# A change to a kernel

A Trainium2 kernel in Tile. Each change is traced through the code before it is run; then its result is given, and at the end why.

## The inputs

From the reference program:

~~~python
D_MODEL = 1024
BATCH = 1
SEQ = 256
DEPTH = 2
CHUNK = 64
Q_BLOCK = 128
HEAD_DIM = 64
N_HEADS_TOTAL = D_MODEL // HEAD_DIM
N_HEADS_B = N_HEADS_TOTAL // 4
N_HEADS_A = (N_HEADS_TOTAL - N_HEADS_B) // 2
N_HEADS_C = N_HEADS_TOTAL - N_HEADS_A - N_HEADS_B
DIFF_QK_DIM = HEAD_DIM // 2
DIFF_V_DIM = HEAD_DIM
WIDTH_A = N_HEADS_A * HEAD_DIM
WIDTH_B = N_HEADS_B * DIFF_V_DIM
WIDTH_C = N_HEADS_C * HEAD_DIM
B_QK_WIDTH = N_HEADS_B * 2 * DIFF_QK_DIM
D_MIX = WIDTH_A + WIDTH_B + WIDTH_C
IN_COLS = 3 * WIDTH_A + 2 * B_QK_WIDTH + WIDTH_B + 3 * WIDTH_C
LEFT_CHUNKS = 8
BAND = (LEFT_CHUNKS + 1) * CHUNK
REL_CLIP = 128
D_FF = 2816
NORM_EPS = 1e-6
NEG_INF = -1e30
FFN_RESIDUAL_WEIGHT = 0.5
kernel_name = "hybrid_chunk_causal_hymba_encoder"
_drawn_inputs = setup_inputs
def setup_inputs(seed: int = 0) -> dict:
    key = jax.random.key(seed)
    ks = jax.random.split(key, 32)
    f32 = jnp.float32
    def nrm(k, shape, scale):
        return jax.random.normal(k, shape, f32) * scale
    def gain(k, shape):
        return 1.0 + 0.05 * jax.random.normal(k, shape, f32)
    L = DEPTH
    return {
        "x": jax.random.normal(ks[0], (BATCH, SEQ, D_MODEL), f32),
        "ffn1_pre_g": gain(ks[1], (L, D_MODEL)),
        "ffn1_w_gate": nrm(ks[2], (L, D_MODEL, D_FF), D_MODEL ** -0.5),
        "ffn1_w_up": nrm(ks[3], (L, D_MODEL, D_FF), D_MODEL ** -0.5),
        "ffn1_w_down": nrm(ks[4], (L, D_FF, D_MODEL), D_FF ** -0.5),
        "ffn1_post_g": gain(ks[5], (L, D_MODEL)),
        "mix_pre_g": gain(ks[6], (L, D_MODEL)),
        "w_in": nrm(ks[7], (L, D_MODEL, IN_COLS), D_MODEL ** -0.5),
        "rel_bias": nrm(ks[8], (L, N_HEADS_A, 2 * REL_CLIP + 1), 0.2),
        "diff_lambda_q1": nrm(ks[9], (L, DIFF_QK_DIM), 0.1),
        "diff_lambda_k1": nrm(ks[10], (L, DIFF_QK_DIM), 0.1),
        "diff_lambda_q2": nrm(ks[11], (L, DIFF_QK_DIM), 0.1),
        "diff_lambda_k2": nrm(ks[12], (L, DIFF_QK_DIM), 0.1),
        "diff_subln_g": gain(ks[13], (L, DIFF_V_DIM)),
        "w_out": nrm(ks[14], (L, D_MIX, D_MODEL), D_MIX ** -0.5),
        "mix_post_g": gain(ks[15], (L, D_MODEL)),
        "ffn2_pre_g": gain(ks[16], (L, D_MODEL)),
        "ffn2_w_gate": nrm(ks[17], (L, D_MODEL, D_FF), D_MODEL ** -0.5),
        "ffn2_w_up": nrm(ks[18], (L, D_MODEL, D_FF), D_MODEL ** -0.5),
        "ffn2_w_down": nrm(ks[19], (L, D_FF, D_MODEL), D_FF ** -0.5),
        "ffn2_post_g": gain(ks[20], (L, D_MODEL)),
    }
def setup_inputs(seed=0):
    import zlib
    import numpy as np
    out = dict(_drawn_inputs(seed))
    spreads = {}
    factors = {'diff_lambda_q1': 3.978, 'diff_lambda_k1': 8.0}
    for name, (base, spread) in spreads.items():
        noise = np.random.default_rng([zlib.crc32(name.encode()), seed]).standard_normal(out[name].shape)
        drawn = base * np.exp(spread * noise) if base else spread * noise
        out[name] = __import__('jax').numpy.asarray(drawn.astype(out[name].dtype))
    for name, factor in factors.items():
        out[name] = (out[name] * factor).astype(out[name].dtype)
    return out
~~~

## The kernel

This version passes the check below.

~~~python
import math
from contextlib import ExitStack
import concourse.bass as bass
import concourse.tile as tile
from concourse import mybir
from concourse._compat import with_exitstack
from concourse.masks import make_identity
F32 = mybir.dt.float32
F32R = mybir.dt.float32r
BF16 = mybir.dt.bfloat16
AF = mybir.ActivationFunctionType
ALU = mybir.AluOpType
AX = mybir.AxisListType
P = 128
SEQ = 256
D = 1024
KT = D // P
DFF = 2816
KF = DFF // P
DEPTH = 2
CLIP = 128
NH_A, NH_B, NH_C = 6, 4, 6
QA, KA, VA = 0, 384, 768
QB, KB, VB = 1152, 1408, 1664
QC, KC, VC = 1920, 2304, 2688
YA, YB, YC = 0, 384, 640
EPS = 1e-6
NEG = -1e30
BIG = 1e30
CH = 1152
NRAW = 4
NSPLIT = 9
TA = 4
class Stream:
    def __init__(self, nc, raw_pool, split_pool):
        self.nc, self.raw_pool, self.split_pool = nc, raw_pool, split_pool
        self.src, self.raw, self.parts = [], {}, {}
        self.loaded = self.cut = self.used = self.piece = 0
    def add(self, ap, kt, n):
        self.src.append((ap, kt, n))
    def load(self):
        i = self.loaded
        if i >= len(self.src):
            return
        ap, kt, n = self.src[i]
        raw = self.raw_pool.tile([P, CH], F32, tag="raw", name=f"raw{i}")
        self.nc.sync.dma_start(raw[:, : kt * n].rearrange("p (k n) -> p k n", n=n), ap)
        self.raw[i] = raw
        self.loaded += 1
    def ahead(self, pieces):
        for _ in range(pieces):
            i = self.cut
            if i >= len(self.src) or i >= self.used + NSPLIT:
                return
            _, kt, n = self.src[i]
            m = kt * n
            if self.piece == 0:
                self.hi = self.split_pool.tile([P, CH], F32R, tag="whi", name=f"whi{i}")
                self.lo = self.split_pool.tile([P, CH], F32R, tag="wlo", name=f"wlo{i}")
            a, b = ((0, m // 2), (m // 2, m))[self.piece]
            raw = self.raw[i]
            self.nc.scalar.copy(self.hi[:, a:b], raw[:, a:b])
            self.nc.vector.tensor_sub(self.lo[:, a:b], raw[:, a:b], self.hi.bitcast(F32)[:, a:b])
            self.piece += 1
            if self.piece == 2:
                self.parts[i] = (
                    self.hi[:, :m].rearrange("p (k n) -> p k n", n=n),
                    self.lo[:, :m].rearrange("p (k n) -> p k n", n=n),
                )
                self.raw.pop(i)
                self.cut, self.piece = i + 1, 0
                self.load()
    def get(self, i):
        return self.parts[i]
    def done(self, n=1):
        for _ in range(n):
            self.parts.pop(self.used)
            self.used += 1
@with_exitstack
def trunk_kernel(
    ctx: ExitStack,
    tc: tile.TileContext,
    x, f1_pre, f1_gate, f1_up, f1_down, f1_post,
    m_pre, w_in, rel_map, lq1, lk1, lq2, lk2, sub_g, w_out, m_post,
    f2_pre, f2_gate, f2_up, f2_down, f2_post,
    out,
):
    nc = tc.nc
    ctx.enter_context(tc.manual_schedule())
    const = ctx.enter_context(tc.tile_pool(name="const", bufs=1))
    raw_pool = ctx.enter_context(tc.tile_pool(name="raw_pool", bufs=NRAW))
    split_pool = ctx.enter_context(tc.tile_pool(name="split_pool", bufs=NSPLIT))
    act = ctx.enter_context(tc.tile_pool(name="act", bufs=1))
    work = ctx.enter_context(tc.tile_pool(name="work", bufs=2))
    small = ctx.enter_context(tc.tile_pool(name="small", bufs=4))
    psum = ctx.enter_context(tc.tile_pool(name="psum", bufs=4, space=bass.MemoryType.PSUM))
    xs = const.tile([P, 2, D], F32, name="xs")
    x_t = x.rearrange("b (t p) d -> (b p) t d", p=P)
    nc.sync.dma_start(xs[:, 0, :512], x_t[:, 0, :512])
    nc.scalar.dma_start(xs[:, 0, 512:], x_t[:, 0, 512:])
    def row_bcast(ap2d, row, n):
        return ap2d[row : row + 1, :n].broadcast_to([P, n])
    norms = []
    for l in range(DEPTH):
        norms += [(f1_pre, f1_post, l), (m_pre, m_post, l), (f2_pre, f2_post, l)]
    pre_tiles, post_tiles = {}, {}
    def load_pre(i):
        if i < len(norms):
            pre_tiles[i] = work.tile([P, D], F32, tag="gpre", name=f"gpre{i}", bufs=1)
            nc.gpsimd.dma_start(pre_tiles[i], row_bcast(norms[i][0], norms[i][2], D))
    def load_post(i):
        if i < len(norms):
            post_tiles[i] = work.tile([P, D], F32, tag="gpost", name=f"gpost{i}", bufs=1)
            nc.gpsimd.dma_start(post_tiles[i], row_bcast(norms[i][1], norms[i][2], D))
    pre_tiles[0] = work.tile([P, D], F32, tag="gpre", name="gpre0", bufs=1)
    nc.scalar.dma_start(pre_tiles[0], row_bcast(f1_pre, 0, D))
    nc.sync.dma_start(xs[:, 1, :], x_t[:, 1, :])
    ident = const.tile([P, P], F32, name="ident")
    make_identity(nc, ident)
    mhalf = const.tile([P, 4], F32, name="mhalf")
    nc.gpsimd.memset(mhalf, -0.5)
    stream = Stream(nc, raw_pool, split_pool)
    def rows(ap, l, k0, k1, c0, c1):
        return ap[l, k0 * P : k1 * P, c0:c1].rearrange("(k p) n -> p k n", p=P)
    def plan_ffn(gate, up, down, l):
        g = {}
        for key, ap, c0 in (("g", gate, 0), ("u", up, 0), ("g", gate, 1), ("u", up, 1)):
            for h in range(2):
                stream.add(rows(ap, l, 4 * h, 4 * h + 4, c0 * 256, c0 * 256 + 256), 4, 256)
        for f in range(4, KF, 2):
            for ap in (gate, up):
                for j in range(2):
                    c = (f + j) * P
                    stream.add(rows(ap, l, 0, KT, c, c + P), KT, P)
        for k in range(KF):
            stream.add(rows(down, l, k, k + 1, 0, D), 1, D)
    V_CUTS = ((0, 3), (3, 6), (6, 8))
    QK_TILES = (
        [c for j in range(3) for c in (QC + j * P, KC + j * P)]
        + [c for j in range(2) for c in (QB + j * P, KB + j * P)]
        + [c for j in range(3) for c in (QA + j * P, KA + j * P)]
    )
    OUT_ORDER = [5, 6, 7, 3, 4, 0, 1, 2]
    def plan_mix(l):
        for c in (VC, VA):
            for k0, k1 in V_CUTS:
                stream.add(rows(w_in, l, k0, k1, c, c + 384), k1 - k0, 384)
        for h in range(2):
            stream.add(rows(w_in, l, 4 * h, 4 * h + 4, VB, VB + 256), 4, 256)
        for c in QK_TILES:
            stream.add(rows(w_in, l, 0, KT, c, c + P), KT, P)
        for k in OUT_ORDER:
            stream.add(rows(w_out, l, k, k + 1, 0, D), 1, D)
    for l in range(DEPTH):
        plan_ffn(f1_gate, f1_up, f1_down, l)
        plan_mix(l)
        plan_ffn(f2_gate, f2_up, f2_down, l)
    for _ in range(NRAW):
        stream.load()
    negmask = const.tile([P, P], F32, name="negmask")
    tri = const.tile([P, P], F32, name="tri")
    ones = const.tile([P, P], F32, name="ones")
    nc.gpsimd.memset(ones, 1.0)
    nc.gpsimd.memset(negmask, 0.0)
    nc.gpsimd.affine_select(out=negmask, in_=negmask, compare_op=ALU.is_gt, fill=NEG, base=0,
                            pattern=[[1, P]], channel_multiplier=-1)
    nc.gpsimd.affine_select(out=tri, in_=ones, compare_op=ALU.is_ge, fill=0.0, base=0,
                            pattern=[[-1, P]], channel_multiplier=1)
    def rstd_of(v, width, name):
        r = small.tile([P, 4], F32, tag="r", name=f"r_{name}")
        nc.gpsimd.tensor_tensor(r[:, :width], v, mhalf[:, :width], ALU.pow)
        return r
    def halves_mean(ss, name):
        v = small.tile([P, 1], F32, tag="v", name=f"v_{name}")
        nc.vector.tensor_scalar(v, ss[:, 0:1], ss[:, 1:2], EPS, ALU.add, ALU.add)
        return v
    HALVES = (slice(0, 512), slice(512, 1024))
    ROOT = 1.0 / 32.0
    def mean_square(src, ss, h, nm):
        junk = work.tile([P, 512], BF16, tag="junk", name=f"junk_{nm}_{h}", bufs=1)
        nc.scalar.activation(junk, src, AF.Square, scale=ROOT, accum_out=ss[:, h : h + 1])
    def split_copy(hi, lo, src):
        nc.scalar.copy(hi, src)
        nc.vector.tensor_sub(lo, src, hi.bitcast(F32))
    class Norm:
        def __init__(self, i, t):
            self.i, self.t, self.nm = i, t, f"{i}_{t}"
        def post(self, banks, weight, slack=lambda k: None, last=None):
            i, t, nm = self.i - 1, self.t, "post" + self.nm
            ss = small.tile([P, 4], F32, tag="ss", name=f"ss_{nm}")
            fg = work.tile([P, D], F32, tag="fg", name=f"fg_{nm}", bufs=1)
            for h in range(2):
                mean_square(banks[h], ss, h, nm)
                nc.vector.scalar_tensor_tensor(fg[:, HALVES[h]], banks[h], weight, post_tiles[i][:, HALVES[h]],
                                               ALU.mult, ALU.mult)
            r = rstd_of(halves_mean(ss, nm), 1, nm)
            slack(0)
            if last is None:
                self.begin_pre()
            for h in range(2):
                nc.vector.scalar_tensor_tensor(xs[:, t, HALVES[h]], fg[:, HALVES[h]], r[:, 0:1],
                                               xs[:, t, HALVES[h]], ALU.mult, ALU.add)
                if last is None:
                    self.half_pre(h)
                else:
                    last(t, h)
            if last is None:
                self.end_pre()
                slack(1)
        def begin_pre(self):
            self.ss = small.tile([P, 4], F32, tag="ss", name=f"sp_{self.nm}")
            self.xg = work.tile([P, D], F32, tag="xg", name=f"xg_{self.nm}", bufs=1)
        def half_pre(self, h):
            t, sl = self.t, HALVES[h]
            mean_square(xs[:, t, sl], self.ss, h, "pre" + self.nm)
            eng = nc.gpsimd if h == 0 else nc.vector
            eng.tensor_mul(self.xg[:, sl], xs[:, t, sl], pre_tiles[self.i][:, sl])
        def end_pre(self):
            self.r = rstd_of(halves_mean(self.ss, "pre" + self.nm), 1, "pre" + self.nm)
        def turn(self, xT):
            xTh, xTl = xT
            t, xg = self.t, self.xg
            nc.vector.tensor_scalar(xg[:, :512], xg[:, :512], self.r[:, 0:1], None, ALU.mult)
            nc.scalar.activation(xg[:, 512:], xg[:, 512:], AF.Copy, scale=self.r[:, 0:1])
            for h in range(2):
                pt = psum.tile([P, 4, P], F32, tag="rot", name=f"pt_{self.nm}_{h}")
                for k in range(4):
                    c = h * 512 + k * P
                    nc.tensor.transpose(pt[:, k, :], xg[:, c : c + P], ident)
                split_copy(xTh[:, 4 * h : 4 * h + 4, t * P : t * P + P],
                           xTl[:, 4 * h : 4 * h + 4, t * P : t * P + P], pt)
    def mm3(ps, ah, al, bh, bl, first, last):
        nc.tensor.matmul(ps, lhsT=ah, rhs=bh, start=first, stop=False)
        nc.tensor.matmul(ps, lhsT=ah, rhs=bl, start=False, stop=False)
        nc.tensor.matmul(ps, lhsT=al, rhs=bh, start=False, stop=last)
    def tokens_out(ps, xTh, xTl, chunks, t):
        k, total = 0, sum(stream.src[c][1] for c in chunks)
        ts = slice(t * P, t * P + P)
        for c in chunks:
            wh, wl = stream.get(c)
            for j in range(stream.src[c][1]):
                mm3(ps, xTh[:, k, ts], xTl[:, k, ts], wh[:, j, :], wl[:, j, :], k == 0, k == total - 1)
                k += 1
    def cols_out(ps, xTh, xTl, c):
        wh, wl = stream.get(c)
        for k in range(KT):
            mm3(ps, wh[:, k, :], wl[:, k, :], xTh[:, k, :], xTl[:, k, :], k == 0, k == KT - 1)
    def down(i, aTh, aTl, order, tail, weight, early):
        n, c0 = len(order), stream.used
        banks = [[psum.tile([P, 512], F32, tag="acc", name=f"acc{i}_{t}_{h}") for h in range(2)] for t in range(2)]
        def one(j, t):
            wh, wl = stream.get(c0 + j)
            k = order[j]
            ts = slice(t * P, t * P + P)
            for h in range(2):
                mm3(banks[t][h], aTh[:, k, ts], aTl[:, k, ts], wh[:, 0, HALVES[h]], wl[:, 0, HALVES[h]],
                    j == 0, j == n - 1)
        for j in range(n - tail):
            one(j, 0)
            one(j, 1)
            stream.done()
            early(j, 0)
            stream.ahead(6)
        for j in range(n - tail, n):
            one(j, 0)
            early(j, 0)
        if i + 1 == 3 * DEPTH:
            def store(t, h):
                nc.sync.dma_start(out_t[:, t, HALVES[h]], xs[:, t, HALVES[h]])
            for t in range(2):
                Norm(i + 1, t).post(banks[t], weight, last=store)
                if t == 0:
                    for j in range(n - tail, n):
                        one(j, 1)
                        stream.done()
            return None
        n0, n1 = Norm(i + 1, 0), Norm(i + 1, 1)
        n0.post(banks[0], weight)
        for j in range(n - tail, n - 1):
            one(j, 1)
            stream.done()
        xT = new_xT(i + 1)
        n0.turn(xT)
        one(n - 1, 1)
        stream.done()
        stream.ahead(4)
        n1.post(banks[1], weight, slack=lambda k: stream.ahead(2))
        load_post(i + 1)
        return xT, lambda: n1.turn(xT)
    def new_xT(i):
        return (
            act.tile([P, KT, SEQ], F32R, tag="xTh", name=f"xTh{i}"),
            act.tile([P, KT, SEQ], F32R, tag="xTl", name=f"xTl{i}"),
        )
    def ffn(i, xT, turn1):
        xTh, xTl = xT
        c = stream.used
        hTh = act.tile([P, KF, SEQ], F32R, tag="bigh", name=f"hTh{i}")
        hTl = act.tile([P, KF, SEQ], F32R, tag="bigl", name=f"hTl{i}")
        pairs = [[c, c + 1], [c + 2, c + 3], [c + 4, c + 5], [c + 6, c + 7]]
        def gate(p, t):
            pg = psum.tile([P, 256], F32, tag="rot", name=f"pg{i}_{p}_{t}")
            tokens_out(pg, xTh, xTl, pairs[2 * p], t)
            sg = work.tile([P, 512], F32, tag="ta", bufs=TA, name=f"sgt{i}_{p}_{t}")
            nc.scalar.activation(sg[:, :256], pg, AF.Silu)
            return sg
        def up(sg, p, t):
            pu = psum.tile([P, 256], F32, tag="rot", name=f"pu{i}_{p}_{t}")
            tokens_out(pu, xTh, xTl, pairs[2 * p + 1], t)
            h = work.tile([P, 512], F32, tag="tb", bufs=TA, name=f"ht{i}_{p}_{t}")
            nc.vector.tensor_mul(h[:, :256], sg[:, :256], pu)
            return h
        def token_close(h, p, t):
            pt = psum.tile([P, 2, P], F32, tag="rot", name=f"pth{i}_{p}_{t}")
            for j in range(2):
                nc.tensor.transpose(pt[:, j, :], h[:, j * P : j * P + P], ident)
            split_copy(hTh[:, 2 * p : 2 * p + 2, t * P : t * P + P],
                       hTl[:, 2 * p : 2 * p + 2, t * P : t * P + P], pt)
        sg00 = gate(0, 0)
        stream.ahead(1)
        h00 = up(sg00, 0, 0)
        sg10 = gate(1, 0)
        turn1()
        token_close(h00, 0, 0)
        stream.ahead(2)
        sg01 = gate(0, 1)
        stream.done(2)
        stream.ahead(4)
        h01 = up(sg01, 0, 1)
        stream.done(2)
        stream.ahead(4)
        sg11 = gate(1, 1)
        stream.done(2)
        stream.ahead(4)
        token_close(h01, 0, 1)
        h10 = up(sg10, 1, 0)
        h11 = up(sg11, 1, 1)
        stream.done(2)
        stream.ahead(4)
        token_close(h10, 1, 0)
        load_pre(i + 1)
        closing = [(h11, 1, 1)]
        for f in range(4, KF, 2):
            cc = stream.used
            pg = psum.tile([P, 2, SEQ], F32, tag="rot", name=f"pg{i}_{f}")
            for j in range(2):
                cols_out(pg[:, j, :], xTh, xTl, cc + j)
            while closing:
                token_close(*closing.pop())
            sg = work.tile([P, 512], F32, tag="ta", bufs=TA, name=f"sg{i}_{f}")
            nc.scalar.activation(sg, pg.rearrange("p a b -> p (a b)"), AF.Silu)
            stream.done(2)
            stream.ahead(6)
            pu = psum.tile([P, 2, SEQ], F32, tag="rot", name=f"pu{i}_{f}")
            for j in range(2):
                cols_out(pu[:, j, :], xTh, xTl, cc + 2 + j)
            h = work.tile([P, 512], F32, tag="tb", bufs=TA, name=f"h{i}_{f}")
            nc.vector.tensor_mul(h, sg, pu.rearrange("p a b -> p (a b)"))
            hv = h.rearrange("p (a b) -> p a b", a=2)
            split_copy(hTh[:, f : f + 2, :], hTl[:, f : f + 2, :], hv)
            stream.done(2)
            stream.ahead(6)
        return down(i, hTh, hTl, list(range(KF)), 6, 0.5, lambda j, k: None)
    def mix(i, l, xT, turn1):
        xTh, xTl = xT
        lam_init = 0.8 - 0.6 * math.exp(-0.3 * l)
        big = act.tile([P, KF, SEQ], F32, tag="bigh", name=f"big{l}")
        qkT = big[:, :16, :]
        vyb = act.tile([P, 4 * D + NH_A * SEQ], F32, tag="bigl", name=f"vyb{l}")
        v = vyb[:, : 2 * D].rearrange("p (t d) -> p t d", t=2)
        y = vyb[:, 2 * D : 4 * D].rearrange("p (t d) -> p t d", t=2)
        c = stream.used
        vgroups = [(YC, [c, c + 1, c + 2], 384, "acc"), (YA, [c + 3, c + 4, c + 5], 384, "acc"),
                   (YB, [c + 6, c + 7], 256, "rot")]
        def values(g, t):
            y0, chunks, n, tag = vgroups[g]
            pv = psum.tile([P, 512], F32, tag=tag, name=f"pv{l}_{g}_{t}")
            tokens_out(pv[:, :n], xTh, xTl, chunks, t)
            (nc.scalar.copy if g != 1 else nc.vector.tensor_copy)(v[:, t, y0 : y0 + n], pv[:, :n])
        values(0, 0)
        stream.ahead(2)
        values(1, 0)
        turn1()
        stream.ahead(2)
        nc.scalar.preload_act_table_set("natural_log_exp_and_others")
        values(0, 1)
        stream.done(3)
        stream.ahead(6)
        values(1, 1)
        stream.done(3)
        stream.ahead(6)
        values(2, 0)
        values(2, 1)
        stream.done(2)
        stream.ahead(6)
        alibi, dist, dneg = big[:, 16 : 16 + NH_B, :], big[:, 20, :], big[:, 21, :]
        nc.gpsimd.iota(dist, pattern=[[-1, SEQ]], base=P, channel_multiplier=1,
                       allow_small_or_imprecise_dtypes=True)
        nc.vector.scalar_tensor_tensor(dneg, dist, -1.0, dist, ALU.mult, ALU.min)
        for h in range(NH_B):
            slope = 2.0 ** (-8.0 * (h + 1) / NH_B)
            nc.gpsimd.tensor_scalar(out=alibi[:, h, :], in0=dneg, scalar1=slope, scalar2=None, op0=ALU.mult)
        nc.gpsimd.memset(alibi[0:64, :, 192:256], NEG)
        biasA = vyb[:, 4 * D :].rearrange("p (h s) -> p h s", h=NH_A)
        nc.gpsimd.dma_start(biasA, rel_map[l])
        nc.gpsimd.memset(biasA[0:64, :, 192:256], NEG)
        lt = work.tile([P, 512], F32, tag="tc", bufs=2, name=f"lt{l}")
        lv = lt[:, :128].rearrange("p (a b) -> p a b", b=32)
        for j, ap in enumerate((lq1, lk1, lq2, lk2)):
            nc.gpsimd.dma_start(lv[:, j, :], row_bcast(ap, l, 32))
        gsub = small.tile([P, 64], F32, tag="gsub", name=f"gsub{l}", bufs=1)
        nc.gpsimd.dma_start(gsub, row_bcast(sub_g, l, 64))
        lp = lt[:, 128:192].rearrange("p (a b) -> p a b", b=32)
        ls = small.tile([P, 4], F32, tag="ls", name=f"ls{l}", bufs=1)
        for m in range(2):
            nc.vector.tensor_mul(lp[:, m, :], lv[:, 2 * m, :], lv[:, 2 * m + 1, :])
        nc.vector.tensor_reduce(ls[:, 0:2], lp, AX.X, ALU.add)
        nc.scalar.activation(ls[:, 2:4], ls[:, 0:2], AF.Exp)
        nlam = small.tile([P, 1], F32, tag="nlam", name=f"nlam{l}", bufs=1)
        nc.vector.tensor_sub(nlam, ls[:, 3:4], ls[:, 2:3])
        nc.vector.tensor_scalar(nlam, nlam, -lam_init, None, ALU.add)
        nc.vector.tensor_scalar(gsub, gsub, 1.0 - lam_init, None, ALU.mult)
        load_pre(i + 1)
        def project(f):
            pp = psum.tile([P, SEQ], F32, tag="rot", name=f"pp{l}_{f}")
            cols_out(pp, xTh, xTl, stream.used)
            if f % 2 == 0:
                nc.scalar.activation(qkT[:, f, :], pp, AF.Copy, scale=(32 ** -0.5 if 6 <= f < 10 else 0.125))
            else:
                nc.scalar.copy(qkT[:, f, :], pp)
        def head_c(h):
            nm = f"c{l}_{h}"
            fq, fk, b = 2 * (h // 2), 2 * (h // 2) + 1, 64 * (h % 2)
            q, k = qkT[b : b + 64, fq, :], qkT[b : b + 64, fk, :]
            s = psum.tile([P, 384], F32, tag="acc", name=f"s_{nm}")
            nc.tensor.matmul(s[:, 0:256], lhsT=k[:, 0:P], rhs=q, start=True, stop=True)
            nc.tensor.matmul(s[:, 256:384], lhsT=k[:, P:SEQ], rhs=q[:, P:SEQ], start=True, stop=True)
            z = work.tile([P, 512], F32, tag="ta", bufs=TA, name=f"z_{nm}")[:, :384]
            zv = z.rearrange("p (a b) -> p a b", b=P)
            sv = s.rearrange("p (a b) -> p a b", b=P)
            nc.vector.tensor_add(zv[:, 0:3:2, :], sv[:, 0:3:2, :], negmask.unsqueeze(1).broadcast_to([P, 2, P]))
            nc.vector.tensor_copy(zv[:, 1, :], sv[:, 1, :])
            e = work.tile([P, 512], F32, tag="tb", bufs=TA, name=f"e_{nm}")[:, :384]
            nc.scalar.activation(e, z, AF.Abs)
            nc.scalar.activation(e, e, AF.Exp, scale=-1.0)
            nc.scalar.activation(e, e, AF.Ln, bias=1.0)
            sp = work.tile([P, 512], F32, tag="tc", bufs=2, name=f"sp_{nm}")[:, :384]
            nc.vector.scalar_tensor_tensor(sp, z, 0.0, e, ALU.max, ALU.add)
            yield
            u = psum.tile([P, 384], F32, tag="acc", name=f"u_{nm}")
            nc.tensor.matmul(u[:, 0:P], lhsT=tri, rhs=sp[:, 0:P], start=True, stop=True)
            nc.tensor.matmul(u[:, P:256], lhsT=tri, rhs=sp[:, P:256], start=True, stop=False)
            nc.tensor.matmul(u[:, P:256], lhsT=ones, rhs=sp[:, 256:384], start=False, stop=True)
            nc.tensor.matmul(u[:, 256:384], lhsT=tri, rhs=sp[:, 256:384], start=True, stop=True)
            nc.vector.tensor_sub(z, z, u)
            nc.scalar.activation(e, z, AF.Exp)
            yield
            o = psum.tile([P, 2, 64], F32, tag="acc", name=f"o_{nm}")
            vs = slice(YC + 64 * h, YC + 64 * h + 64)
            nc.tensor.matmul(o[:, 0, :], lhsT=e[:, 0:P], rhs=v[:, 0, vs], start=True, stop=True)
            nc.tensor.matmul(o[:, 1, :], lhsT=e[:, P:256], rhs=v[:, 0, vs], start=True, stop=False)
            nc.tensor.matmul(o[:, 1, :], lhsT=e[:, 256:384], rhs=v[:, 1, vs], start=False, stop=True)
            nc.scalar.copy(y[:, :, vs], o)
            yield
        def soft(nm, s, bias, tag):
            p = work.tile([P, 512], F32, tag=tag, bufs=TA, name=f"p_{nm}")[:, :384]
            st = small.tile([P, 4], F32, tag="st" + tag, name=f"st_{nm}")
            for t, (a, b) in enumerate(((0, P), (P, 384))):
                nc.vector.tensor_add(p[:, a:b], s[:, a:b], bias[:, SEQ - (b - a) : SEQ])
                nc.vector.tensor_reduce(st[:, t : t + 1], p[:, a:b], AX.X, ALU.max, negate=True)
                nc.scalar.activation(p[:, a:b], p[:, a:b], AF.Exp, bias=st[:, t : t + 1],
                                     accum_out=st[:, 2 + t : 3 + t])
            return p, st
        def weighted(nm, p, vs, tag):
            pT = psum.tile([P, 3, P], F32, tag=tag, name=f"pT_{nm}")
            for j in range(3):
                nc.tensor.transpose(pT[:, j, :], p[:, j * P : j * P + P], ident)
            w = work.tile([P, 4, P], F32, tag="tc", bufs=2, name=f"wT_{nm}")[:, :3, :]
            nc.scalar.copy(w, pT)
            yield
            o = psum.tile([P, 2, 64], F32, tag=tag, name=f"o_{nm}")
            nc.tensor.matmul(o[:, 0, :], lhsT=w[:, 0, :], rhs=v[:, 0, vs], start=True, stop=True)
            nc.tensor.matmul(o[:, 1, :], lhsT=w[:, 1, :], rhs=v[:, 0, vs], start=True, stop=False)
            nc.tensor.matmul(o[:, 1, :], lhsT=w[:, 2, :], rhs=v[:, 1, vs], start=False, stop=True)
            yield o
        def scores(nm, q, k, tag):
            s = psum.tile([P, 384], F32, tag=tag, name=f"s_{nm}")
            nc.tensor.matmul(s[:, 0:P], lhsT=q[:, 0:P], rhs=k[:, 0:P], start=True, stop=True)
            nc.tensor.matmul(s[:, P:384], lhsT=q[:, P:SEQ], rhs=k, start=True, stop=True)
            return s
        def head_b(h):
            fq, fk = 6 + 2 * (h // 2), 7 + 2 * (h // 2)
            ps = []
            for m in range(2):
                b = 64 * (h % 2) + 32 * m
                s = scores(f"b{l}_{h}_{m}", qkT[b : b + 32, fq, :], qkT[b : b + 32, fk, :], "acc")
                ps.append(soft(f"b{l}_{h}_{m}", s, alibi[:, h, :], ("ta", "tb")[m]))
            (p0, st0), (p1, st1) = ps
            ri = small.tile([P, 4], F32, tag="ri", name=f"rib{l}_{h}")
            nc.vector.reciprocal(ri[:, 0:2], st0[:, 2:4])
            nc.vector.reciprocal(ri[:, 2:4], st1[:, 2:4])
            fac = small.tile([P, 2], F32, tag="fac", name=f"fac{l}_{h}")
            nc.vector.scalar_tensor_tensor(fac, st0[:, 2:4], nlam, ri[:, 2:4], ALU.mult, ALU.mult)
            for t, (a, b) in enumerate(((0, P), (P, 384))):
                nc.vector.scalar_tensor_tensor(p0[:, a:b], p1[:, a:b], fac[:, t : t + 1], p0[:, a:b],
                                               ALU.mult, ALU.add)
            yield
            vs = slice(YB + 64 * h, YB + 64 * h + 64)
            o = None
            for o in weighted(f"b{l}_{h}", p0, vs, "acc"):
                if o is None:
                    yield
            for t in range(2):
                nc.vector.tensor_scalar(y[:, t, vs], o[:, t, :], ri[:, t : t + 1], None, ALU.mult)
            yield
        def subnorm():
            for t in range(2):
                yb = y[:, t, YB : YB + 256].rearrange("p (h d) -> p h d", h=NH_B)
                sq = work.tile([P, 2 * NH_B, 64], F32, tag="ta", bufs=TA, name=f"sq{l}_{t}")[:, :NH_B, :]
                nc.vector.tensor_mul(sq, yb, yb)
                ss = small.tile([P, 4], F32, tag="ss", name=f"sb{l}_{t}")
                nc.vector.tensor_reduce(ss, sq, AX.X, ALU.add)
                nc.vector.tensor_scalar(ss, ss, 1.0 / 64, EPS, ALU.mult, ALU.add)
                r = rstd_of(ss, 4, f"sub{l}_{t}")
                nc.vector.tensor_mul(sq, yb, r.unsqueeze(2).broadcast_to([P, NH_B, 64]))
                nc.vector.tensor_mul(yb, sq, gsub.unsqueeze(1).broadcast_to([P, NH_B, 64]))
        def head_a(h):
            nm = f"a{l}_{h}"
            fq, fk, b = 10 + 2 * (h // 2), 11 + 2 * (h // 2), 64 * (h % 2)
            s = scores(nm, qkT[b : b + 64, fq, :], qkT[b : b + 64, fk, :], "rot")
            p, st = soft(nm, s, biasA[:, h, :], "ta")
            ri = small.tile([P, 2], F32, tag="ri", name=f"ria{l}_{h}")
            nc.vector.reciprocal(ri, st[:, 2:4])
            yield
            vs = slice(YA + 64 * h, YA + 64 * h + 64)
            o = None
            for o in weighted(nm, p, vs, "rot"):
                if o is None:
                    yield
            for t in range(2):
                nc.scalar.activation(y[:, t, vs], o[:, t, :], AF.Copy, scale=ri[:, t : t + 1])
            yield
        def turn(k, yTh, yTl):
            pt = psum.tile([P, 2, P], F32, tag="rot", name=f"pty{l}_{k}")
            for t in range(2):
                nc.tensor.transpose(pt[:, t, :], y[:, t, k * P : k * P + P], ident)
            split_copy(yTh[:, k, :], yTl[:, k, :], pt.rearrange("p a b -> p (a b)"))
        heads = [head_c(h) for h in range(NH_C)] + [head_b(h) for h in range(NH_B)] + [head_a(h) for h in range(NH_A)]
        steps = {}
        for n, (kind, h) in enumerate([("c", h) for h in range(NH_C)] + [("b", h) for h in range(NH_B)]
                                      + [("a", h) for h in range(NH_A)]):
            for k, gap in enumerate((0, 2, 3) if kind != "b" else (0, 3, 4)):
                steps.setdefault(2 + n + gap, []).append((k, n))
        def slot(f):
            for k, n in sorted(steps.get(f, []), reverse=True):
                next(heads[n])
            if f == 2 + NH_C + NH_B + 4:
                subnorm()
        for f in range(16):
            project(f)
            slot(f)
            stream.done()
            stream.ahead(6)
        yTh, yTl = new_xT(f"y{l}")
        turn(5, yTh, yTl)
        slot(16)
        def early(j, k):
            if j == 0:
                slot(17)
                turn(6, yTh, yTl)
            elif j == 1:
                slot(18)
                turn(7, yTh, yTl)
                turn(3, yTh, yTl)
            elif j == 2:
                slot(19)
                turn(4, yTh, yTl)
                turn(0, yTh, yTl)
            elif j == 3:
                slot(20)
                turn(1, yTh, yTl)
            elif j == 4:
                turn(2, yTh, yTl)
                nc.scalar.preload_act_table_set("silu_and_others")
        return down(i, yTh, yTl, OUT_ORDER, 5, 1.0, early)
    out_t = out.rearrange("b (t p) d -> (b p) t d", p=P)
    nc.scalar.preload_act_table_set("silu_and_others")
    first = [Norm(0, t) for t in range(2)]
    cur = new_xT(0)
    for t in range(2):
        first[t].begin_pre()
        for h in range(2):
            first[t].half_pre(h)
        first[t].end_pre()
        if t == 0:
            first[t].turn(cur)
            stream.ahead(4)
    stream.ahead(8)
    load_post(0)
    turn1 = lambda: first[1].turn(cur)
    for i in range(3 * DEPTH):
        after = mix(i, i // 3, cur, turn1) if i % 3 == 1 else ffn(i, cur, turn1)
        if after is not None:
            cur, turn1 = after
_INS = [
    "x", "ffn1_pre_g", "ffn1_w_gate", "ffn1_w_up", "ffn1_w_down", "ffn1_post_g",
    "mix_pre_g", "w_in", "rel_map", "diff_lambda_q1", "diff_lambda_k1", "diff_lambda_q2",
    "diff_lambda_k2", "diff_subln_g", "w_out", "mix_post_g",
    "ffn2_pre_g", "ffn2_w_gate", "ffn2_w_up", "ffn2_w_down", "ffn2_post_g",
]
_OUTS = [((1, SEQ, D), "float32")]
def kernel(**inputs):
    import numpy as _np
    import concourse.bacc as _bacc
    import concourse.tile as _tile
    from concourse import mybir as _mybir
    from concourse.bass_utils import run_bass_kernel_spmd as _run
    nc = _bacc.Bacc("TRN2", target_bir_lowering=False, num_devices=1)
    rb = _np.asarray(inputs["rel_bias"])
    dist = _np.clip(P + _np.arange(P)[:, None] - _np.arange(SEQ)[None, :], -CLIP, CLIP) + CLIP
    inputs = dict(inputs, rel_map=rb[:, :, dist].transpose(0, 2, 1, 3))
    arrays, args = {}, []
    for name in _INS:
        a = _np.ascontiguousarray(inputs[name])
        arrays[f"in_{name}_dram"] = a
        args.append(nc.dram_tensor(f"in_{name}_dram", a.shape, _mybir.dt.from_np(a.dtype), kind="ExternalInput").ap())
    for i, (shape, dtype) in enumerate(_OUTS):
        dt = _mybir.dt.from_np(_np.dtype(dtype))
        args.append(nc.dram_tensor(f"out_{i}_dram", shape, dt, kind="ExternalOutput").ap())
    with _tile.TileContext(nc) as tc:
        trunk_kernel(tc, *args)
    r = _run(nc, [arrays], core_ids=[0])
    got = tuple(r.results[0][f"out_{i}_dram"] for i in range(len(_OUTS)))
    return got[0]
~~~

## The check

Each version is built for the chip and then run in the instruction-level simulator with its race detector on. The run must end, and the outputs must be finite and agree with the reference within bounds. A version can fail by a data race, a semaphore race, a deadlock, NaN or inf, wrong values, a read of memory that it has not written, or a refusal by the build. The simulator fills memory that was never written with NaN and refuses most reads of bytes that still belong to an earlier tile. Tile gives a tile its slot at its first write; tiles of one tag take their slots in the order in which the code first writes them, while other ready work may be reordered; a deadlock over slots is found when the kernel is built.

## Change 1, to the kernel above

~~~diff
--- before.py
+++ after.py
@@ -36,6 +36,7 @@
         self.nc, self.raw_pool, self.split_pool = nc, raw_pool, split_pool
         self.src, self.raw, self.parts = [], {}, {}
         self.loaded = self.cut = self.used = self.piece = 0
+        self.spare, self.in_spare = [], set()
     def add(self, ap, kt, n):
         self.src.append((ap, kt, n))
     def load(self):
@@ -50,13 +51,19 @@
     def ahead(self, pieces):
         for _ in range(pieces):
             i = self.cut
-            if i >= len(self.src) or i >= self.used + NSPLIT:
+            if i >= len(self.src):
                 return
+            if self.piece == 0:
+                if i < self.used + NSPLIT + len(self.in_spare):
+                    self.hi = self.split_pool.tile([P, CH], F32R, tag="whi", name=f"whi{i}")
+                    self.lo = self.split_pool.tile([P, CH], F32R, tag="wlo", name=f"wlo{i}")
+                elif self.spare:
+                    self.hi, self.lo = self.spare.pop(0)
+                    self.in_spare.add(i)
+                else:
+                    return
             _, kt, n = self.src[i]
             m = kt * n
-            if self.piece == 0:
-                self.hi = self.split_pool.tile([P, CH], F32R, tag="whi", name=f"whi{i}")
-                self.lo = self.split_pool.tile([P, CH], F32R, tag="wlo", name=f"wlo{i}")
             a, b = ((0, m // 2), (m // 2, m))[self.piece]
             raw = self.raw[i]
             self.nc.scalar.copy(self.hi[:, a:b], raw[:, a:b])
@@ -75,6 +82,7 @@
     def done(self, n=1):
         for _ in range(n):
             self.parts.pop(self.used)
+            self.in_spare.discard(self.used)
             self.used += 1
 @with_exitstack
 def trunk_kernel(
@@ -92,7 +100,7 @@
     split_pool = ctx.enter_context(tc.tile_pool(name="split_pool", bufs=NSPLIT))
     act = ctx.enter_context(tc.tile_pool(name="act", bufs=1))
     work = ctx.enter_context(tc.tile_pool(name="work", bufs=2))
-    small = ctx.enter_context(tc.tile_pool(name="small", bufs=4))
+    small = ctx.enter_context(tc.tile_pool(name="small", bufs=3))
     psum = ctx.enter_context(tc.tile_pool(name="psum", bufs=4, space=bass.MemoryType.PSUM))
     xs = const.tile([P, 2, D], F32, name="xs")
     x_t = x.rearrange("b (t p) d -> (b p) t d", p=P)
@@ -189,11 +197,14 @@
             i, t, nm = self.i - 1, self.t, "post" + self.nm
             ss = small.tile([P, 4], F32, tag="ss", name=f"ss_{nm}")
             fg = work.tile([P, D], F32, tag="fg", name=f"fg_{nm}", bufs=1)
+            def gained(h):
+                nc.vector.scalar_tensor_tensor(fg[:, HALVES[h]], banks[h], weight, post_tiles[i][:, HALVES[h]],
+                                               ALU.mult, ALU.mult)
             for h in range(2):
                 mean_square(banks[h], ss, h, nm)
-                nc.vector.scalar_tensor_tensor(fg[:, HALVES[h]], banks[h], weight, post_tiles[i][:, HALVES[h]],
-                                               ALU.mult, ALU.mult)
+            gained(0)
             r = rstd_of(halves_mean(ss, nm), 1, nm)
+            gained(1)
             slack(0)
             if last is None:
                 self.begin_pre()
@@ -217,11 +228,12 @@
             eng.tensor_mul(self.xg[:, sl], xs[:, t, sl], pre_tiles[self.i][:, sl])
         def end_pre(self):
             self.r = rstd_of(halves_mean(self.ss, "pre" + self.nm), 1, "pre" + self.nm)
+            xg = self.xg
+            nc.vector.tensor_scalar(xg[:, :512], xg[:, :512], self.r[:, 0:1], None, ALU.mult)
+            nc.scalar.activation(xg[:, 512:], xg[:, 512:], AF.Copy, scale=self.r[:, 0:1])
         def turn(self, xT):
             xTh, xTl = xT
             t, xg = self.t, self.xg
-            nc.vector.tensor_scalar(xg[:, :512], xg[:, :512], self.r[:, 0:1], None, ALU.mult)
-            nc.scalar.activation(xg[:, 512:], xg[:, 512:], AF.Copy, scale=self.r[:, 0:1])
             for h in range(2):
                 pt = psum.tile([P, 4, P], F32, tag="rot", name=f"pt_{self.nm}_{h}")
                 for k in range(4):
@@ -245,7 +257,7 @@
         wh, wl = stream.get(c)
         for k in range(KT):
             mm3(ps, wh[:, k, :], wl[:, k, :], xTh[:, k, :], xTl[:, k, :], k == 0, k == KT - 1)
-    def down(i, aTh, aTl, order, tail, weight, early):
+    def down(i, aTh, aTl, order, tail, weight, early, free):
         n, c0 = len(order), stream.used
         banks = [[psum.tile([P, 512], F32, tag="acc", name=f"acc{i}_{t}_{h}") for h in range(2)] for t in range(2)]
         def one(j, t):
@@ -253,7 +265,7 @@
             k = order[j]
             ts = slice(t * P, t * P + P)
             for h in range(2):
-                mm3(banks[t][h], aTh[:, k, ts], aTl[:, k, ts], wh[:, 0, HALVES[h]], wl[:, 0, HALVES[h]],
+                mm3(banks[t][h], aTh(k)[:, 0, ts], aTl(k)[:, 0, ts], wh[:, 0, HALVES[h]], wl[:, 0, HALVES[h]],
                     j == 0, j == n - 1)
         for j in range(n - tail):
             one(j, 0)
@@ -261,9 +273,11 @@
             stream.done()
             early(j, 0)
             stream.ahead(6)
+        free()
         for j in range(n - tail, n):
             one(j, 0)
             early(j, 0)
+            stream.ahead(4)
         if i + 1 == 3 * DEPTH:
             def store(t, h):
                 nc.sync.dma_start(out_t[:, t, HALVES[h]], xs[:, t, HALVES[h]])
@@ -283,10 +297,11 @@
         n0.turn(xT)
         one(n - 1, 1)
         stream.done()
-        stream.ahead(4)
-        n1.post(banks[1], weight, slack=lambda k: stream.ahead(2))
-        load_post(i + 1)
-        return xT, lambda: n1.turn(xT)
+        n1.post(banks[1], weight, slack=lambda k: stream.ahead(1))
+        def turn1():
+            n1.turn(xT)
+            load_post(i + 1)
+        return xT, turn1
     def new_xT(i):
         return (
             act.tile([P, KT, SEQ], F32R, tag="xTh", name=f"xTh{i}"),
@@ -295,8 +310,19 @@
     def ffn(i, xT, turn1):
         xTh, xTl = xT
         c = stream.used
-        hTh = act.tile([P, KF, SEQ], F32R, tag="bigh", name=f"hTh{i}")
-        hTl = act.tile([P, KF, SEQ], F32R, tag="bigl", name=f"hTl{i}")
+        hh, hl = [], []
+        def new_h():
+            hh.extend([act.tile([P, 4096], F32R, tag="bigh1", name=f"hh1_{i}"),
+                       act.tile([P, 1536], F32R, tag="bigh2", name=f"hh2_{i}")])
+            hl.extend([act.tile([P, 3584], F32R, tag="bigl1", name=f"hl1_{i}"),
+                       act.tile([P, 2048], F32R, tag="bigl2", name=f"hl2_{i}")])
+        def tiles(pair, first, k, n=1):
+            part, k = (0, k) if k < first else (1, k - first)
+            return pair[part][:, k * SEQ : (k + n) * SEQ].rearrange("p (k t) -> p k t", t=SEQ)
+        def hT_hi(k, n=1):
+            return tiles(hh, 16, k, n)
+        def hT_lo(k, n=1):
+            return tiles(hl, 14, k, n)
         pairs = [[c, c + 1], [c + 2, c + 3], [c + 4, c + 5], [c + 6, c + 7]]
         def gate(p, t):
             pg = psum.tile([P, 256], F32, tag="rot", name=f"pg{i}_{p}_{t}")
@@ -314,26 +340,24 @@
             pt = psum.tile([P, 2, P], F32, tag="rot", name=f"pth{i}_{p}_{t}")
             for j in range(2):
                 nc.tensor.transpose(pt[:, j, :], h[:, j * P : j * P + P], ident)
-            split_copy(hTh[:, 2 * p : 2 * p + 2, t * P : t * P + P],
-                       hTl[:, 2 * p : 2 * p + 2, t * P : t * P + P], pt)
+            ts = slice(t * P, t * P + P)
+            split_copy(hT_hi(2 * p, 2)[:, :, ts], hT_lo(2 * p, 2)[:, :, ts], pt)
         sg00 = gate(0, 0)
-        stream.ahead(1)
         h00 = up(sg00, 0, 0)
         sg10 = gate(1, 0)
         turn1()
-        token_close(h00, 0, 0)
-        stream.ahead(2)
         sg01 = gate(0, 1)
         stream.done(2)
-        stream.ahead(4)
         h01 = up(sg01, 0, 1)
         stream.done(2)
         stream.ahead(4)
         sg11 = gate(1, 1)
         stream.done(2)
         stream.ahead(4)
+        new_h()
+        token_close(h00, 0, 0)
+        h10 = up(sg10, 1, 0)
         token_close(h01, 0, 1)
-        h10 = up(sg10, 1, 0)
         h11 = up(sg11, 1, 1)
         stream.done(2)
         stream.ahead(4)
@@ -357,18 +381,18 @@
             h = work.tile([P, 512], F32, tag="tb", bufs=TA, name=f"h{i}_{f}")
             nc.vector.tensor_mul(h, sg, pu.rearrange("p a b -> p (a b)"))
             hv = h.rearrange("p (a b) -> p a b", a=2)
-            split_copy(hTh[:, f : f + 2, :], hTl[:, f : f + 2, :], hv)
+            split_copy(hT_hi(f, 2), hT_lo(f, 2), hv)
             stream.done(2)
             stream.ahead(6)
-        return down(i, hTh, hTl, list(range(KF)), 6, 0.5, lambda j, k: None)
+        def free():
+            hh1, hl1 = hh[0], hl[0]
+            stream.spare = [(hh1[:, :CH], hh1[:, CH : 2 * CH]), (hl1[:, :CH], hl1[:, CH : 2 * CH]),
+                            (hh1[:, 2 * CH : 3 * CH], hl1[:, 2 * CH : 3 * CH])]
+        return down(i, hT_hi, hT_lo, list(range(KF)), 6, 0.5, lambda j, k: None, free)
     def mix(i, l, xT, turn1):
         xTh, xTl = xT
         lam_init = 0.8 - 0.6 * math.exp(-0.3 * l)
-        big = act.tile([P, KF, SEQ], F32, tag="bigh", name=f"big{l}")
-        qkT = big[:, :16, :]
-        vyb = act.tile([P, 4 * D + NH_A * SEQ], F32, tag="bigl", name=f"vyb{l}")
-        v = vyb[:, : 2 * D].rearrange("p (t d) -> p t d", t=2)
-        y = vyb[:, 2 * D : 4 * D].rearrange("p (t d) -> p t d", t=2)
+        v = act.tile([P, 2, D], F32, tag="bigl2", name=f"v{l}")
         c = stream.used
         vgroups = [(YC, [c, c + 1, c + 2], 384, "acc"), (YA, [c + 3, c + 4, c + 5], 384, "acc"),
                    (YB, [c + 6, c + 7], 256, "rot")]
@@ -393,34 +417,41 @@
         values(2, 1)
         stream.done(2)
         stream.ahead(6)
-        alibi, dist, dneg = big[:, 16 : 16 + NH_B, :], big[:, 20, :], big[:, 21, :]
-        nc.gpsimd.iota(dist, pattern=[[-1, SEQ]], base=P, channel_multiplier=1,
-                       allow_small_or_imprecise_dtypes=True)
-        nc.vector.scalar_tensor_tensor(dneg, dist, -1.0, dist, ALU.mult, ALU.min)
-        for h in range(NH_B):
-            slope = 2.0 ** (-8.0 * (h + 1) / NH_B)
-            nc.gpsimd.tensor_scalar(out=alibi[:, h, :], in0=dneg, scalar1=slope, scalar2=None, op0=ALU.mult)
-        nc.gpsimd.memset(alibi[0:64, :, 192:256], NEG)
-        biasA = vyb[:, 4 * D :].rearrange("p (h s) -> p h s", h=NH_A)
-        nc.gpsimd.dma_start(biasA, rel_map[l])
-        nc.gpsimd.memset(biasA[0:64, :, 192:256], NEG)
-        lt = work.tile([P, 512], F32, tag="tc", bufs=2, name=f"lt{l}")
-        lv = lt[:, :128].rearrange("p (a b) -> p a b", b=32)
-        for j, ap in enumerate((lq1, lk1, lq2, lk2)):
-            nc.gpsimd.dma_start(lv[:, j, :], row_bcast(ap, l, 32))
+        qkT = act.tile([P, 16, SEQ], F32, tag="bigh1", name=f"qkT{l}")
+        big2 = act.tile([P, 6, SEQ], F32, tag="bigh2", name=f"big2_{l}")
+        yb = act.tile([P, 2 * D + NH_A * SEQ], F32, tag="bigl1", name=f"yb{l}")
+        y = yb[:, : 2 * D].rearrange("p (t d) -> p t d", t=2)
+        biasA = yb[:, 2 * D :].rearrange("p (h s) -> p h s", h=NH_A)
+        alibi, dist, dneg = big2[:, :NH_B, :], big2[:, 4, :], big2[:, 5, :]
+        lt = small.tile([P, 192], F32, tag="lt", bufs=1, name=f"lt{l}")
+        lv, lp = lt[:, :128].rearrange("p (a b) -> p a b", b=32), lt[:, 128:].rearrange("p (a b) -> p a b", b=32)
         gsub = small.tile([P, 64], F32, tag="gsub", name=f"gsub{l}", bufs=1)
-        nc.gpsimd.dma_start(gsub, row_bcast(sub_g, l, 64))
-        lp = lt[:, 128:192].rearrange("p (a b) -> p a b", b=32)
         ls = small.tile([P, 4], F32, tag="ls", name=f"ls{l}", bufs=1)
-        for m in range(2):
-            nc.vector.tensor_mul(lp[:, m, :], lv[:, 2 * m, :], lv[:, 2 * m + 1, :])
-        nc.vector.tensor_reduce(ls[:, 0:2], lp, AX.X, ALU.add)
-        nc.scalar.activation(ls[:, 2:4], ls[:, 0:2], AF.Exp)
         nlam = small.tile([P, 1], F32, tag="nlam", name=f"nlam{l}", bufs=1)
-        nc.vector.tensor_sub(nlam, ls[:, 3:4], ls[:, 2:3])
-        nc.vector.tensor_scalar(nlam, nlam, -lam_init, None, ALU.add)
-        nc.vector.tensor_scalar(gsub, gsub, 1.0 - lam_init, None, ALU.mult)
-        load_pre(i + 1)
+        def fetch_small():
+            nc.gpsimd.iota(dist, pattern=[[-1, SEQ]], base=P, channel_multiplier=1,
+                           allow_small_or_imprecise_dtypes=True)
+            for j, ap in enumerate((lq1, lk1, lq2, lk2)):
+                nc.gpsimd.dma_start(lv[:, j, :], row_bcast(ap, l, 32))
+            nc.gpsimd.dma_start(gsub, row_bcast(sub_g, l, 64))
+            nc.gpsimd.dma_start(biasA, rel_map[l])
+        def make_alibi():
+            nc.vector.scalar_tensor_tensor(dneg, dist, -1.0, dist, ALU.mult, ALU.min)
+            for h in range(NH_B):
+                slope = 2.0 ** (-8.0 * (h + 1) / NH_B)
+                nc.gpsimd.tensor_scalar(out=alibi[:, h, :], in0=dneg, scalar1=slope, scalar2=None, op0=ALU.mult)
+            nc.gpsimd.memset(alibi[0:64, :, 192:256], NEG)
+            nc.gpsimd.memset(biasA[0:64, :, 192:256], NEG)
+        def make_lambda():
+            for m in range(2):
+                nc.vector.tensor_mul(lp[:, m, :], lv[:, 2 * m, :], lv[:, 2 * m + 1, :])
+            nc.vector.tensor_reduce(ls[:, 0:2], lp, AX.X, ALU.add)
+            nc.scalar.activation(ls[:, 2:4], ls[:, 0:2], AF.Exp)
+            nc.vector.tensor_sub(nlam, ls[:, 3:4], ls[:, 2:3])
+            nc.vector.tensor_scalar(nlam, nlam, -lam_init, None, ALU.add)
+            nc.vector.tensor_scalar(gsub, gsub, 1.0 - lam_init, None, ALU.mult)
+            load_pre(i + 1)
+        setup = {0: fetch_small, 2: make_alibi, 4: make_lambda}
         def project(f):
             pp = psum.tile([P, SEQ], F32, tag="rot", name=f"pp{l}_{f}")
             cols_out(pp, xTh, xTl, stream.used)
@@ -496,7 +527,7 @@
                 s = scores(f"b{l}_{h}_{m}", qkT[b : b + 32, fq, :], qkT[b : b + 32, fk, :], "acc")
                 ps.append(soft(f"b{l}_{h}_{m}", s, alibi[:, h, :], ("ta", "tb")[m]))
             (p0, st0), (p1, st1) = ps
-            ri = small.tile([P, 4], F32, tag="ri", name=f"rib{l}_{h}")
+            ri = small.tile([P, 4], F32, tag="ri", bufs=6, name=f"rib{l}_{h}")
             nc.vector.reciprocal(ri[:, 0:2], st0[:, 2:4])
             nc.vector.reciprocal(ri[:, 2:4], st1[:, 2:4])
             fac = small.tile([P, 2], F32, tag="fac", name=f"fac{l}_{h}")
@@ -529,7 +560,7 @@
             fq, fk, b = 10 + 2 * (h // 2), 11 + 2 * (h // 2), 64 * (h % 2)
             s = scores(nm, qkT[b : b + 64, fq, :], qkT[b : b + 64, fk, :], "rot")
             p, st = soft(nm, s, biasA[:, h, :], "ta")
-            ri = small.tile([P, 2], F32, tag="ri", name=f"ria{l}_{h}")
+            ri = small.tile([P, 2], F32, tag="ri", bufs=6, name=f"ria{l}_{h}")
             nc.vector.reciprocal(ri, st[:, 2:4])
             yield
             vs = slice(YA + 64 * h, YA + 64 * h + 64)
@@ -559,6 +590,8 @@
         for f in range(16):
             project(f)
             slot(f)
+            if f in setup:
+                setup[f]()
             stream.done()
             stream.ahead(6)
         yTh, yTl = new_xT(f"y{l}")
@@ -582,7 +615,10 @@
             elif j == 4:
                 turn(2, yTh, yTl)
                 nc.scalar.preload_act_table_set("silu_and_others")
-        return down(i, yTh, yTl, OUT_ORDER, 5, 1.0, early)
+        def free():
+            sp = act.tile([P, 4096], F32R, tag="bigh1", name=f"spare{l}")
+            stream.spare = [(sp[:, 1024 * k : 1024 * k + 1024], sp[:, 1024 * k + 1024 : 1024 * k + 2048]) for k in (0, 2)]
+        return down(i, lambda k: yTh[:, k : k + 1, :], lambda k: yTl[:, k : k + 1, :], OUT_ORDER, 5, 1.0, early, free)
     out_t = out.rearrange("b (t p) d -> (b p) t d", p=P)
     nc.scalar.preload_act_table_set("silu_and_others")
     first = [Norm(0, t) for t in range(2)]
~~~

### Trace

1. Hunks in order.
- `Stream`: new `spare`, `in_spare`; `ahead` takes a pool pair if `i < used + NSPLIT + len(in_spare)`, else a spare pair; `done` discards.
- `small` bufs 4 to 3.
- `post`: both `mean_square` first, `gained(0)`, rstd, `gained(1)`.
- The `xg` scaling moves from `turn` to `end_pre`.
- `down`: accessors `aTh(k)`, `free()` before the tail, `ahead(4)` per tail trip; `load_post` moves into `turn1`.
- `ffn`: hT split into tags `bigh1` (4096), `bigh2` (1536), `bigl1` (3584), `bigl2` (2048); fewer `ahead` calls; `free` lends parts of `hh1`, `hl1`.
- `mix`: `v` on `bigl2`, `qkT` on `bigh1`, `big2` on `bigh2`, `yb` on `bigl1`; `lt` in `small`; setup at f = 0, 2, 4; `ri` bufs 6; `free` allocates `spare{l}` on `bigh1`.

2. Space. 4096+1536 = 3584+2048 = 5632 = 22×256, as before. Mix tiles: `qkT` 4096, `big2` 1536, `yb` 2048+1536 = 3584, `v` 2048; each equals its tag's size. In `small`, `lt` adds 768 B and `ri` two slots of 32 B, while seven tags (r, v, ss, stta, sttb, fac share the default) lose a slot each, six by count. Net growth is under 1 KiB. The passing total by hand: raw 18432, split 82944, act 61440, work 38912 (gpre, gpost, fg, xg 16384, junk 1024, ta and tb 16384, tc 4096 give 37888 on recount), const about 10272, small about 1300: near 212270 B against roughly 212992 B usable. New total: +768 +64 −192 = about 212910 B. The margin is thin under 32 B padding; the Trainium skill gives the limit only as about 208 KiB.

3. Accessors. `hT_hi`: k<16 in part 0, k = 16..21 gives 6×256 = 1536. `hT_lo`: k<14 in part 0 (3584), 14..21 gives 2048. Pairs begin at even k, and 14 and 16 are even, so no pair straddles.

4. Do the ffn spares overwrite live activations? `free()` follows j = 0..15 for both t. `hh1` holds k 0..15, `hl1` k 0..13; the tail reads k = 16..21, all in part 1. Slices end at 3×1152 = 3456, inside 3584. The writes are to the same tiles, so Tile tracks write after read. The dtype is F32R as for pool pairs.

5. Pool count. Live chunks are `used..i-1`, pool-held ones number `i - used - len(in_spare)`, so the condition keeps them below 9 before a new pair. The check is skipped at piece 1, which only finishes a pair already taken.

6. Ffn 0 down, with c0 the first down chunk and F = c0+22. After j = 15, `used` = c0+16 and `cut` has caught up to c0+25 (three chunks per trip against one done). Tail `ahead(4)`: i = c0+25 fails `i < c0+25`, takes spare 0; the bound becomes c0+26; i = c0+26 takes spare 1; c0+27 takes spare 2. Spares are F+3, F+4, F+5; `cut` = F+6. Six `done` bring `used` to F, bound F+12. The slack cuts F+6 in two pieces; `cut` = F+7.

7. Mix start. `values(0,0)` reads F..F+2; `ahead(2)` cuts F+7; `values(1,0)` reads F+3..F+5, the spares; chunk sizes 1152, 1152, 768 fit CH. `values(1,1)` reads them last, then `done(3)`. `values(2,·)` needs F+6, F+7, present. `qkT`, `big2`, `yb` are first written in `project(0)` and `fetch_small`, after the spares' last readers, so `hh1`, `hl1` release first. `v` on `bigl2` waits for `hl2`, last read in `one(n-1,1)`, earlier in code. `stream.spare` is empty by then. Later cuts: F+8 after `turn1`, then three per `ahead(6)`, always ahead of `project`.

8. Mix down, n = 8, tail 5. After j = 2, `used` = c0+3, bound c0+12 = F+4. `cut` has held at the bound through the projection loop. `free()` runs after `early(2)`, which includes `slot(19)`. `spare{l}` needs the `bigh1` slot of `qkT`. The last read of `qkT`: head n = 15 stage 0 at f = 17, in `early(0)`. So the slot is free before the first spare write in tail j = 3. Spares are F+4, F+5, each 4×256 = 1024, fitting the 1024 slices; the `rearrange` over `[:, :m]` is exact. `cut` = F+6. Five `done` give `used` = F, bound F+11; slack cuts F+6; `cut` = F+7.

9. Ffn 2 start: is every `get` satisfied with the removed `ahead` calls? `gate(0,0)` F, F+1; `up` F+2, F+3; `gate(1,0)` F+4, F+5. `gate(0,1)`, `up(·,0,1)` reuse them; `used` = F+4, `ahead(4)` cuts F+7, F+8. `gate(1,1)` is the last read of the spares; `done(2)`, `ahead(4)` cuts F+9, F+10. `new_h()` and `token_close(h00)` then write `hh1`, after that last read. `up(sg10,1,0)` finds F+6, F+7. `ahead(4)` gives F+11, F+12; f = 4 needs F+8..F+11, present.

10. Ffn 2 to ffn 3: spares F+3..F+5 (1024 each) live in `hh1_2`, `hl1_2`, last read by `gate(1,1)`, before `new_h`. Ffn 0: prologue `ahead(4)`, `ahead(8)` give `cut` = 6, covering chunks 0..5; after `used` = 4, chunks 6, 7; then 8, 9; then 10, 11; f = 4 reads 8, 9, then `ahead(6)`. Covered with no slack. Last ffn: `i >= len(src)` returns, spares unused.

11. Slots in ffn. `ta`: sg00, sg10, sg01, sg11, four of four. `tb`: h00, h01, h10, h11, four. `rot`: each psum tile but `pg` at f = 4, where a `token_close` comes between, is evacuated directly after its matmuls; `pu` readers need only an `sg` already made. No cycle.

12. `small` at three. `r`: post r is last read in the `xs` update; pre r is now read inside `end_pre`; at most two live. `ss`: post ss, then pre ss, one live at a time. `v`: consumed at once. `stta`: read within stage 0 of each head (`reciprocal`, `fac`). `fac`: same stage. `ri` lives 3 or 4 slots, at most five live, six slots under one tag with equal bufs. `subnorm`'s `ss`, `r` close per t.

13. `xg` (bufs 1). Prologue: t = 0 turns before t = 1 begins. In `down`, `n0.turn` precedes `n1.post`. Scaling happens once per Norm, since `end_pre` runs once and `turn` no longer scales. With `last` set neither runs.

14. `load_post(i+1)`: `turn1` closes over `down`'s `i`; it runs in the next block, after `post_tiles[i]` was last read and before the next `down`. `load_post(5)` runs in ffn 5. The prologue keeps `load_post(0)`.

15. `post` reorder: ScalarE reads both banks, then VectorE reads bank 0 and 1; Tile serialises two engines on one bank per tile. `fg` halves are written before the `xs` update.

16. Setup order. `fetch_small` f = 0, `make_alibi` f = 2, `make_lambda` f = 4. First `head_b` stage is n = 6 at f = 8, first `head_a` at f = 12, `subnorm` at 16. All readers follow their writers. The `biasA` memset follows its DMA on a tracked tile. `lp` is `lt[:, 128:]`, 64 columns, two rows of 32. `load_pre(i+1)` follows `n1`'s `half_pre`, as needed.

17. Weighing. No certain fault appears. The riskiest new access is the first write to `spare{l}` and to `hh1`/`qkT` on `bigh1`; the first is closed by `slot(17)` in `early(0)` preceding `free()`, the second by `new_h()` standing after `gate(1, 1)` and `qkT` after `values(1, 1)`. The possible fault is space, with a margin of well under 1 KiB by step 2. The forecast is a pass, with a build refusal the main alternative.

Verdict before the run: it passes the check (chance of passing: 66 in 100).

### Result

The version passed the check.

## Why change 1 passed

A near version deadlocked:

~~~text
DeadlockException: Deadlock detected!
Tile raw98_3221 (needed by I-3222, InstDMACopy from kernel.py::48) is waiting for a slot of tag 'raw' of pool 'raw_pool' (bufs=4); all of that tag's slots are held by raw94_2934, raw95_3009, raw96_3084, raw97_3152.
Tile rib0_3_3208 (needed by I-3209, InstReciprocal from kernel.py::531) is waiting for a slot of tag 'ri' of pool 'small' (bufs=3); all of that tag's slots are held by rib0_0_2996, rib0_1_3071, rib0_2_3139.
If the tiles on a line above must be live at the same time, raise bufs= for their tag or give some of them another tag.
  line 666, in kernel: with _tile.TileContext(nc) as tc:
~~~

From that version to this one:

~~~diff
--- before.py
+++ after.py
@@ -528,5 +528,5 @@
                 ps.append(soft(f"b{l}_{h}_{m}", s, alibi[:, h, :], ("ta", "tb")[m]))
             (p0, st0), (p1, st1) = ps
-            ri = small.tile([P, 4], F32, tag="ri", name=f"rib{l}_{h}")
+            ri = small.tile([P, 4], F32, tag="ri", bufs=6, name=f"rib{l}_{h}")
             nc.vector.reciprocal(ri[:, 0:2], st0[:, 2:4])
             nc.vector.reciprocal(ri[:, 2:4], st1[:, 2:4])
@@ -561,5 +561,5 @@
             s = scores(nm, qkT[b : b + 64, fq, :], qkT[b : b + 64, fk, :], "rot")
             p, st = soft(nm, s, biasA[:, h, :], "ta")
-            ri = small.tile([P, 2], F32, tag="ri", name=f"ria{l}_{h}")
+            ri = small.tile([P, 2], F32, tag="ri", bufs=6, name=f"ria{l}_{h}")
             nc.vector.reciprocal(ri, st[:, 2:4])
             yield
~~~

The weakest place was the cut of `small` from `bufs=4` to `bufs=3`, which tag `ri` cannot bear. The rule comes from the check and the message: a tile gets its slot at its first write and waits while all slots of its tag are held.

From the code, `steps` puts `head_b`'s first stage at f = 8, 9, 10, 11 and its last stage, the `tensor_scalar(y[:, t, vs], o[:, t, :], ri[:, t : t + 1], ...)` read, at f = 12 to 15. At f = 11 four `ri` tiles are live; the pool's `bufs=4` protected them in the earlier kernel.

The near version had three slots. The message names `rib0_3_3208`, needed by the reciprocal I-3209, waiting on `rib0_0_2996`, `rib0_1_3071`, `rib0_2_3139`. The read that frees the first comes later in the code, also on VectorE, whose queue the Trainium skill (PSUM — Partial Sum Buffer) calls strict FIFO; `tc.manual_schedule()` likely keeps that order. The wait of `raw98_3221` is likely a consequence, the `tensor_sub` that frees a raw slot standing behind I-3209.

`tag="ri", bufs=6`, on both `rib` and `ria`, closes this: the peak is four live tiles. The build found that deadlock, so no program resulted. The passing version on a chip: not run.

The trace in hindsight. Step 12 decided it, with steps 7 to 10 closing the spare slots. Step 12's "at most five live" is too high: the peak is four, from f = 11 to 14, since `slot` runs later stages first. The step did not note that three slots deadlock. Step 7's "three per `ahead(6)`" holds only for the first two calls: the third meets the bound F+17 and cuts two chunks, and each call in the projection loop cuts one, still ahead of `project`. Step 2's "small about 1300" is 1216 B (7×4×32 + 256 + 32 + 32), so the totals are 212192 B before and 212832 B after, not "about 212910 B". Step 2 rested on a guess, 32 B padding against a limit of about 208 KiB; the result settles that the kernel fits.

To carry over. When a pool's default `bufs` is lowered, list every tag that inherits it and count, from the staged schedule, how many of its tiles lie between first write and last read at once. Where `tc.manual_schedule()` keeps the code's order and the read that frees a slot stands behind the waiting first write on the same engine, as here, a tag whose peak equalled the old default needs its own `bufs=`, or some of its tiles another tag, or that read moved ahead of the write.
